# A change to a kernel

A Trainium2 kernel in raw Bass. Each change is traced through the code before it is run; then its result is given, and at the end why.

## The inputs

From the reference program:

~~~python
D_MODEL = 1024
BATCH = 1
SEQ = 512
DEPTH = 4
DEC_BATCH = 1
DEC_SEQ = 32
PAST_LEN = 256
CHUNK = 64
EPS = 1e-6
NEG_INF = -1e30
MIXER_PATTERN = ('gla', 'band_attn', 'rglru')
GLA_HEADS = 4
GLA_DK = D_MODEL // 2 // GLA_HEADS
GLA_DV = D_MODEL // GLA_HEADS
GLA_GATE_RANK = 16
GLA_GATE_TAU = 16.0
GLA_IN = 2 * GLA_HEADS * GLA_DK + 2 * GLA_HEADS * GLA_DV
ATT_HEADS = 16
ATT_DH = D_MODEL // ATT_HEADS
ATT_PREV_CHUNKS = 8
ATT_BAND = ATT_PREV_CHUNKS * CHUNK
ATT_MAX_REL = 128
LRU_WIDTH = ((4 * D_MODEL // 3 + 255) // 256) * 256
LRU_BLOCKS = 16
LRU_BLOCK = LRU_WIDTH // LRU_BLOCKS
CONV_WIDTH = 4
LRU_C = 8.0
D_FF = ((8 * D_MODEL // 3 + 255) // 256) * 256
kernel_name = 'hybrid_streaming_encoder_step'
~~~

The reference program's inputs, by name, type and shape:

~~~text
x_prompt: float32 [1, 512, 1024]
x_sample: float32 [1, 32, 1024]
state_l0_gla: float32 [1, 4, 128, 256]
cache_l1_k: float32 [1, 256, 16, 64]
cache_l1_v: float32 [1, 256, 16, 64]
state_l2_h: float32 [1, 1536]
state_l2_conv: float32 [1, 3, 1536]
state_l3_gla: float32 [1, 4, 128, 256]
l0_norm_mix: float32 [1024]
l0_gla_w_in: float32 [1024, 3072]
l0_gla_w_gate_a: float32 [1024, 16]
l0_gla_w_gate_b: float32 [16, 512]
l0_gla_b_gate: float32 [512]
l0_gla_head_norm: float32 [256]
l0_gla_w_out: float32 [1024, 1024]
l0_norm_ffn: float32 [1024]
l0_ffn_w_in: float32 [1024, 5632]
l0_ffn_w_out: float32 [2816, 1024]
l1_norm_mix: float32 [1024]
l1_att_w_qkv: float32 [1024, 3072]
l1_att_rel_bias: float32 [16, 257]
l1_att_w_out: float32 [1024, 1024]
l1_norm_ffn: float32 [1024]
l1_ffn_w_in: float32 [1024, 5632]
l1_ffn_w_out: float32 [2816, 1024]
l2_norm_mix: float32 [1024]
l2_lru_w_in: float32 [1024, 3072]
l2_lru_conv_w: float32 [4, 1536]
l2_lru_conv_b: float32 [1536]
l2_lru_w_rgate: float32 [16, 96, 96]
l2_lru_b_rgate: float32 [1536]
l2_lru_w_igate: float32 [16, 96, 96]
l2_lru_b_igate: float32 [1536]
l2_lru_lambda: float32 [1536]
l2_lru_w_out: float32 [1536, 1024]
l2_norm_ffn: float32 [1024]
l2_ffn_w_in: float32 [1024, 5632]
l2_ffn_w_out: float32 [2816, 1024]
l3_norm_mix: float32 [1024]
l3_gla_w_in: float32 [1024, 3072]
l3_gla_w_gate_a: float32 [1024, 16]
l3_gla_w_gate_b: float32 [16, 512]
l3_gla_b_gate: float32 [512]
l3_gla_head_norm: float32 [256]
l3_gla_w_out: float32 [1024, 1024]
l3_norm_ffn: float32 [1024]
l3_ffn_w_in: float32 [1024, 5632]
l3_ffn_w_out: float32 [2816, 1024]
final_norm: float32 [1024]
~~~

## The kernel

This version passes the check below. Parts that the changes do not touch are left out, as marked.

~~~python
from contextlib import ExitStack
import concourse.bass as bass
from concourse import mybir
F32 = mybir.dt.float32
F32R = mybir.dt.float32r
U32 = mybir.dt.uint32
ALU = mybir.AluOpType
ACT = mybir.ActivationFunctionType
AX = mybir.AxisListType
ds = bass.ds
P = 128
D_MODEL, SEQ, DEC_SEQ, PAST = 1024, 512, 32, 256
TOK = SEQ + DEC_SEQ
HALF = TOK // 2
XT = D_MODEL // P
EPS = 1e-6
NEG_INF = -1e30
GLA_HEADS, GLA_DK, GLA_DV, GATE_RANK, GATE_TAU = 4, 128, 256, 16, 16.0
CHUNK = 64
NCHUNK = SEQ // CHUNK
QT = SEQ // P
VT = GLA_DV // P
ATT_HEADS, ATT_DH, MAX_REL = 16, 64, 128
PAIRS = ATT_HEADS // 2
REL = 2 * MAX_REL + 1
BT_ROW = SEQ + P
CT = PAST // P
# ... lines 28 to 35 stand in the diff
NGROUP = LT // GT
CPAD = CONV_W - 1
# ... lines 38 to 42 left out
CH = CW // 2
# ... lines 44 to 54 left out
FT = D_FF // P
FH = FT // 2
KMAX = 12
# ... lines 58 to 65 left out
    at, out = 0, {}
# ... lines 67 to 73 left out
MIXERS = ["gla", "att", "lru", "gla"]
MIX_BLOCKS = {"gla": 1 + 6 * GLA_HEADS, "att": 3 * PAIRS, "lru": 2 * LT}
MIX_OUT_K = {"gla": XT, "att": XT, "lru": LT}
# ... lines 77 to 83 stand in the diff
    return base, at
def encoder_step(nc, d, o, layers=4):
    base, total_blocks = schedule(layers)
    stat_of, n_stat = {}, 0
# ... lines 88 to 94 left out
    last = layers - 1
    ctx = ExitStack()
    with ctx:
        def sb(name, shape, dt=F32, c=ctx):
            return c.enter_context(nc.sbuf_tensor(name, shape, dt))
        def sem(name):
            return ctx.enter_context(nc.semaphore(name))
# ... lines 102 to 105 left out
        w_hi = [sb(f"w_hi{s}", [P, KMAX, P], F32R) for s in range(2)]
        w_lo = [sb(f"w_lo{s}", [P, KMAX, P], F32R) for s in range(2)]
        ident = sb("ident", [P, P])
        mean_x = sb("mean_x", [P, 1])
        mean_h = sb("mean_h", [P, P])
        eps = sb("eps", [P, 1])
# ... lines 112 to 116 left out
        rms5 = sb("rms5", [P, QT + 1])
        row_sq = sb("row_sq", [P, QT + 1])
        inv5 = sb("inv5", [P, QT + 1])
        rstd = sb("rstd", [P, TOK])
# ... lines 121 to 137 left out
        def make_gla(a):
# ... lines 139 to 145 left out
            b.update(low=a("gla_low", [2 * GATE_RANK, TOK]), wb=a("gla_wb", [2 * GATE_RANK, GLA_HEADS * GLA_DK]),
# ... lines 147 to 149 left out
                     y_hi=a("gla_y_hi", [P, XT, TOK], F32R))
# ... lines 151 to 166 left out
        def make_lru(a):
            b = {n: a("lru_" + n, [P, GT, CW]) for n in ("xc", "r", "i", "t", "a")}
            b.update(gate=a("lru_gate", [P, GT, TOK]), xp=[a(f"lru_xp{c}", [P, CW + CPAD + 1]) for c in range(2)],
                     gate_w=a("lru_gate_w", [P, 2, len(GATE_LIST), P]),
                     tail=a("lru_tail", [P, 8, LT]), y_hi=a("lru_y_hi", [P, LT, TOK], F32R))
            with ExitStack() as c:
                b["h"] = sb("lru_h", [P, LT, TOK], F32, c)
            b["y_lo"] = a("lru_y_lo", [P, LT, TOK], F32R)
# ... lines 175 to 181 stand in the diff
        aux = [ctx.enter_context(nc.psum_tensor(f"aux{i}", [P, 2, 512], F32)) for i in range(2)]
        A0, A1, A2, A3 = (aux[i // 2][:, i % 2, :] for i in range(4))
        def halves(ap):
            return ap.rearrange("p (a n) -> p a n", a=2)
        def one(t, m, cols=slice(0, TOK), rows=slice(0, P)):
            return t[rows, ds(m, 1), cols].rearrange("p a n -> p (a n)")
        bias_dram = nc.dram_tensor("bias_scratch", (ATT_HEADS, BT_ROW), F32).ap()
        s_vec, s_rel, s_bs = sem("vec_rows_in"), sem("rel_in"), sem("bias_stored")
        s_xr, s_g0 = [sem(f"x_rows_in{t}") for t in range(QT + 1)], sem("first_gain_in")
        s_wz, s_xs, s_x0a, s_rsq = sem("warm_zero"), sem("x_sample"), sem("x_start_act"), sem("row_squares")
# ... lines 192 to 194 left out
        s_hi, s_lo, s_mm, s_free = sem("w_hi"), sem("w_lo"), sem("block_done"), sem("block_read")
        s_xt, s_x0, s_xhi, s_xlo = sem("x_turned"), sem("x_start"), sem("xg_hi"), sem("xg_lo")
        s_xsq, s_xad, s_sq = sem("x_square"), sem("square_added"), sem("squares_summed")
        s_st1, s_rms, s_inv, s_st2, s_rstd = (sem(n) for n in ("mean_mm", "rms", "inv_rms", "inv_spread", "inv_ready"))
        s_sg, s_h, s_hhi, s_hlo = sem("ffn_silu"), sem("ffn_h"), sem("h_hi"), sem("h_lo")
        s_wb, s_gm, s_z, s_abs, s_exp, s_ln, s_mn, s_g, s_b, s_e, s_df, s_ekd = (sem("gla_" + n) for n in (
            "gate_b_in", "gate_mm", "z", "abs", "exp", "ln", "min", "g", "cumsum", "exps", "diff", "exp_kd"))
        s_qe, s_ke, s_kd, s_vtm, s_vte, s_kdm, s_kde, s_atm, s_ate, s_um, s_s, s_om, s_oe, s_sil = (sem("gla_" + n) for n in (
            "qe", "ke", "kd", "v_turned", "v_rows", "kd_turned", "kd_rows", "scores", "masked", "outer", "state",
            "o_mm", "o_read", "silu"))
        s_asm = sem("gla_sample_scores")
        s_at0, s_sin, s_sout, s_hst, s_hrt, s_hn, s_on, s_yv, s_yhi, s_ylo = (sem("gla_" + n) for n in (
            "at_zero", "state_in", "state_out", "head_mean", "head_rms", "head_inv", "o_normed", "y", "y_hi", "y_lo"))
        s_bt = [sem(f"att_bias_in{c}") for c in range(2)]
        s_kc = [sem(f"att_cache_in{c}") for c in range(2)]
        s_btm, s_tm, s_te, s_kvo, s_sm, s_sc, s_p, s_iv, s_pn, s_ptm, s_pte, s_pvm, s_ahi, s_alo = (
# ... lines 211 to 227 stand in the diff
        def heads_at(n):
            return [(h, n - GLA_STEPS * h) for h in range(GLA_HEADS) if 0 <= n - GLA_STEPS * h < 3 * GLA_STEPS]
        def due(n, first, every):
# ... lines 231 to 243 left out
        def gain(name, m):
            return vec_a[:, ds(m + COL_A[name], 1)]
        def norm_after(i, what):
            if what == "mix_out":
                return f"l{i}_norm_ffn"
            return f"l{i + 1}_norm_mix" if i < last else "final_norm"
        def norm_no(i, name):
            if name == "mix_out":
                return stat_of[i, "ffn"]
            return stat_of[i + 1, "mix"] if i < last else stat_of["final"]
        def next_k(i, name):
            n = ORDER.index(name) + 1
            if n < len(ORDER):
                return {"mix_out": MIX_OUT_K[MIXERS[i]], "up0": XT, "down0": FH, "up1": XT, "down1": FH}[ORDER[n]]
            if i == last:
                return None
            return "low" if MIXERS[i + 1] == "gla" else XT
        def split_tiles(i, name):
            return XT * (1 + 2 * i + (name == "down1"))
        X_BANKS = [slot[m // 2][:, m % 2, :] for m in range(4)] + [A0, A1, A2, A3]
# ... lines 264 to 266 left out
        def _(sp):
# ... lines 268 to 278 left out
            def load(b, par, src, kt):
                if not (isinstance(b, int) and b < 2):
                    sp.wait_ge(s_lo, b - 1)
                sp.dma_start(raw[par][:, 0:kt, :], src).then_inc(s_raw[par], 16)
# ... lines 283 to 297 left out
            for i in range(layers):
# ... lines 299 to 331 left out
                elif kind == "att":
                    w = w3(pre + "att_w_qkv")
                    wo_att = w3(pre + "att_w_out")
                    def load_pair(j):
# ... lines 336 to 339 left out
                        for dst, name in ((AT["kc"], "cache_l1_k"), (AT["vc"], "cache_l1_v")):
                            src = d[name].rearrange("a (c p) h e -> (a p) c (h e)", p=P)
                            sp.dma_start(dst[j % 2][:, :, :], src[:, :, j * P:(j + 1) * P]).then_inc(s_kc[j % 2], 16)
                    def store_kv(j):
                        sp.wait_ge(s_te, 3 * j + 3)
                        for n, src in ((4, AT["k_t"]), (5, AT["v_t"])):
                            dst = o[n].rearrange("a (t p) h e -> (a p) t (h e)", p=P)
                            sp.dma_start(dst[:, :, j * P:(j + 1) * P], src[:, 0:QT, :]).then_inc(s_kvo, 16)
                            dst = o[n + 2].rearrange("a t h e -> (a t) (h e)")
                            sp.dma_start(dst[:, j * P:(j + 1) * P], src[0:DEC_SEQ, QT, :]).then_inc(s_kvo, 16)
                    def load_part(n):
# ... lines 351 to 359 stand in the diff
                    sp.wait_ge(s_bs, 16)
# ... lines 361 to 367 stand in the diff
                        if n % 3 == 1 and 1 <= n // 3 - 1 <= PAIRS:
                            store_kv(n // 3 - 2)
# ... lines 370 to 380 left out
                b0, kt = base[i, "mix_out"], MIX_OUT_K[kind]
# ... lines 382 to 385 left out
                if kind == "lru":
                    sp.wait_ge(s_tlr, 1)
                    for n, r0, r1 in ((9, 0, 3), (11, 3, 6), (8, 6, 7), (10, 7, 8)):
                        dst = (o[n][0] if r1 <= 6 else o[n]).rearrange("c (n p) -> (c n) p", p=P)
                        sp.dma_start(dst, LR["tail_rows"][r0 * LT:r1 * LT, :]).then_inc(s_tlo, 16)
                wi, wo = w3(pre + "ffn_w_in"), w3(pre + "ffn_w_out")
                for hf in range(2):
                    b0 = base[i, f"up{hf}"]
                    with sp.Fori(0, FH) as t:
                        for j in range(2):
                            load(b0 + t * 2 + j, (b0 + j) % 2, wi[:, :, ds(t * P + (j * D_FF + hf * FH * P), P)], XT)
                    b0 = base[i, f"down{hf}"]
                    with sp.Fori(0, XT // 2) as m2:
# ... lines 399 to 412 stand in the diff
            act.dma_start(raw[0][:, 0, :].rearrange("p (k n) -> p k n", k=XT), w3("l0_gla_w_gate_a")).then_inc(s_raw[0], 16)
            def split(b, par, kt):
                if kt is None:
                    return
                act.wait_ge(s_raw[par], (b - par) * 8 + 16)
                if not (isinstance(b, int) and b < 2):
                    act.wait_ge(s_mm, b - 1)
                if kt == "low":
                    act.activation(w_hi[par][:, 0:XT, 0:GATE_RANK], raw[par][:, 0, :].rearrange("p (k n) -> p k n", k=XT),
                                   ACT.Copy).then_inc(s_hi, 1)
                else:
                    act.activation(w_hi[par][:, 0:kt, :], raw[par][:, 0:kt, :], ACT.Copy).then_inc(s_hi, 1)
            def xg_split(m, norm):
                act.activation(one(xg_hi, m), one(x, m), ACT.Copy, scale=gain(norm, m)).then_inc(s_xhi, 1)
            def x_square(k, m, par, first=False):
# ... lines 428 to 439 left out
            def stat(k):
                act.wait_ge(s_st1, k)
                act.activation(rms5[:, :], A2[:, 480:481 + QT], ACT.Sqrt, bias=eps[:, 0:1]).then_inc(s_rms, 1)
# ... lines 443 to 573 left out
            def attention(i, b0):
# ... lines 575 to 625 left out
                def step(j, n):
                    if j >= 2 and n < 8:
                        pair_step(j - 2, PAIR_STEPS + n)
                    pair_step(j - 1, n)
                split(b0 + 1, (b0 + 1) % 2, XT)
                stat(stat_of[i, "mix"])
                split(b0 + 2, b0 % 2, XT)
                split(b0 + 3, (b0 + 1) % 2, XT)
                for j in range(1, PAIRS):
# ... lines 635 to 646 stand in the diff
                    act.wait_ge(s_free, b0 + lru_x(n) + 1)
                    act.wait_ge(s_cst, n + 1)
# ... lines 649 to 706 left out
                def step(n):
                    for g, m in groups_at(n):
                        group_step(g, m)
# ... lines 710 to 719 left out
                for n in range(XT * LRU_BLOCKS, XT * LRU_BLOCKS + LRU_PERIOD):
                    if n == XT * LRU_BLOCKS + 1:
                        split(b, b % 2, LT)
# ... lines 723 to 728 stand in the diff
                def two(m2, nxt, ahead=False):
                    for j in range(2):
                        if j or not ahead:
                            split(b0 + m2 * 2 + (j + 1), (p0 + j + 1) % 2, nxt if j else kt)
                        if norm:
                            act.wait_ge(s_free, b0 + m2 * 2 + (j + 1))
# ... lines 735 to 741 stand in the diff
                        two(m2, kt)
                else:
                    with act.Fori(1, XT // 2 - 1) as m2:
                        two(m2, kt)
# ... lines 746 to 752 stand in the diff
                        split(b0 + t * 2 + 1, 1 - b0 % 2, XT)
                        if first and hf == 0:
                            stat(stat_of[i, "ffn"])
                        act.wait_ge(s_free, b0 + t * 2 + 1)
                        act.activation(FF["sg"][:, :], FF["g"][:, :], ACT.Silu).then_inc(s_sg, 1)
                        split(b0 + t * 2 + 2, b0 % 2, nxt)
                        act.wait_ge(s_h, t + (q0 + 1))
                        act.activation(one(FF["h_hi"], t), FF["u"][:, :], ACT.Copy).then_inc(s_hhi, 1)
                    up(0, True, XT)
                    with act.Fori(1, FH - 1) as t:
                        up(t, False, XT)
# ... lines 764 to 775 stand in the diff
            dve.memset(w_lo[1][:, 0:4, :].bitcast(F32), 0.0).then_inc(s_wz, 1)
            dve.memset(mean_x[:, :], 1.0 / D_MODEL)
# ... lines 778 to 782 left out
            dve.memset(eps[:, :], EPS).then_inc(s_cd, 1)
            def split(b, par, kt):
                if kt is None:
                    return
                dve.wait_ge(s_hi, b + 1)
                if kt == "low":
                    dve.tensor_tensor(w_hi[par][:, 0:XT, GATE_RANK:2 * GATE_RANK],
                                      raw[par][:, 0, :].rearrange("p (k n) -> p k n", k=XT),
                                      w_hi[par][:, 0:XT, 0:GATE_RANK].bitcast(F32), ALU.subtract).then_inc(s_lo, 1)
                else:
                    dve.tensor_tensor(w_lo[par][:, 0:kt, :], raw[par][:, 0:kt, :], w_hi[par][:, 0:kt, :].bitcast(F32),
                                      ALU.subtract).then_inc(s_lo, 1)
            def last_square(k):
                dve.wait_ge(s_xsq, XT * k)
                dve.wait_ge(s_xad, (XT - 2) * k)
                dve.tensor_tensor(sq_sum[:, :], sq_sum[:, :], sq_x[(XT - 1) % 2][:, :], ALU.add).then_inc(s_sq, 1)
            def xg_split(m, norm, u):
                dve.wait_ge(s_xhi, u + 1)
                dve.scalar_tensor_tensor(one(xg_lo, m), one(x, m), gain(norm, m), one(xg_hi, m).bitcast(F32),
                                         ALU.mult, ALU.subtract).then_inc(s_xlo, 1)
# ... lines 803 to 806 left out
            def stat(k, dst):
                dve.wait_ge(s_rms, k + 1)
                dve.reciprocal(inv5[:, :], rms5[:, :]).then_inc(s_inv, 1)
                dve.wait_ge(s_st2, k + 1)
                dve.tensor_copy(dst[:, 0:SEQ], A3[:, :])
                dve.tensor_copy(dst[:, SEQ:TOK], A2[:, 0:DEC_SEQ]).then_inc(s_rstd, 1)
                dve.wait_ge(s_rstd, k + 1)
# ... lines 814 to 844 left out
                def step(ins):
                    nonlocal done
                    done += 1
                    ins.then_inc(s_lst, 1)
                    dve.wait_ge(s_lst, done)
# ... lines 850 to 954 left out
                    dve.tensor_tensor(GL["y_lo"][:, m, :], GL["yv"][:, :], GL["y_hi"][:, m, :].bitcast(F32),
                                      ALU.subtract).then_inc(s_ylo, 1)
# ... lines 957 to 999 left out
            def attention(i, b0):
                def take(n):
                    b, (j, part) = b0 + n, (n // 3, n % 3)
                    dst = AT[("q", "k", "v")[part]][j % 2]
                    if j >= 2:
                        dve.wait_ge(s_sm, (j - 1) * 2 * ITEMS)
                        dve.wait_ge(s_tm, (j - 1) * 3)
                    if part:
                        read(b, b % 2, dst[:, :])
                    else:
                        dve.wait_ge(s_mm, b + 1)
                        dve.scalar_tensor_tensor(halves(dst[:, ::-1]), slot[b % 2][:, :, 0:HALF], -ATT_DH ** -0.5,
                                                 halves(rstd[:, :]), ALU.mult, ALU.mult).then_inc(s_free, 1)
# ... lines 1013 to 1035 left out
                    dve.tensor_tensor(AT["y_lo"][:, j, 0:SEQ], A2[:, :], AT["y_hi"][:, j, 0:SEQ].bitcast(F32), ALU.subtract)
                    dve.tensor_tensor(AT["y_lo"][:, j, SEQ:TOK], A3[:, 0:DEC_SEQ],
                                      AT["y_hi"][:, j, SEQ:TOK].bitcast(F32), ALU.subtract).then_inc(s_alo, 1)
# ... lines 1039 to 1045 left out
                def step(j, n):
                    if j >= 2 and n < 8:
                        pair_step(j - 2, PAIR_STEPS + n)
                    pair_step(j - 1, n)
# ... lines 1050 to 1055 left out
                for j in range(1, PAIRS):
                    for n in range(PAIR_STEPS):
                        if n % XT == 0:
# ... lines 1059 to 1071 stand in the diff
                    if part == 0:
                        read(b0 + b, (b0 + b) % 2, LR["gate"][:, n % GT, :])
                        return
                    ps, xp, cut = slot[(b0 + b) % 2], LR["xp"][n % 2], SEQ - HALF
                    dve.wait_ge(s_mm, b0 + b + 1)
# ... lines 1077 to 1090 left out
                def rest(n):
# ... lines 1092 to 1113 left out
                    dve.tensor_tensor(LR["y_lo"][:, n, :], LR["gate"][:, n % GT, :], LR["y_hi"][:, n, :].bitcast(F32),
                                      ALU.subtract).then_inc(s_lylo, 1)
# ... lines 1116 to 1132 left out
                def step(n):
                    for g, m in groups_at(n):
                        group_step(g, m)
# ... lines 1136 to 1149 left out
                take(LRU_BLOCKS - 1)
                b = b0 + LRU_BLOCKS + 1
                for n in range(XT * LRU_BLOCKS, XT * LRU_BLOCKS + LRU_PERIOD):
# ... lines 1153 to 1158 stand in the diff
                def two(m2, nxt, ahead=False):
                    for j in range(2):
# ... lines 1161 to 1163 left out
                        dve.wait_ge(s_mm, b + 1)
                        dve.tensor_tensor(halves(one(x, m)), slot[(p0 + j) % 2][:, :, 0:HALF], halves(one(x, m)),
                                          ALU.add).then_inc(s_free, 1)
                        if norm and isinstance(m, int) and m == XT - 1:
# ... lines 1168 to 1174 stand in the diff
                    two(m2, kt)
# ... lines 1176 to 1182 stand in the diff
                        b, p0 = b0 + t * 2, b0 % 2
                        split(b + 1, 1 - p0, XT)
# ... lines 1185 to 1189 left out
                        dve.wait_ge(s_free, b + 2)
                        dve.wait_ge(s_sg, t + (q0 + 1))
                        dve.tensor_tensor(FF["u"][:, :], FF["sg"][:, :], FF["u"][:, :], ALU.mult).then_inc(s_h, 1)
                        dve.wait_ge(s_hhi, t + (q0 + 1))
                        dve.tensor_tensor(one(FF["h_lo"], t), FF["u"][:, :], one(FF["h_hi"], t).bitcast(F32),
                                          ALU.subtract).then_inc(s_hlo, 1)
                    up(0, True, XT)
                    with dve.Fori(1, FH - 1) as t:
                        up(t, False, XT)
# ... lines 1199 to 1230 stand in the diff
            pe.wait_ge(s_xr[QT], 16)
            for m in range(XT):
# ... lines 1233 to 1248 left out
            def k_step(par, k, kt, hi, lo):
                for w, a, at in ((w_hi, hi, 0), (w_hi, lo, 1), (w_lo, hi, 2)):
                    for hf in range(2):
                        ins = pe.matmul(slot[par][:, hf, 0:HALF], w[par][:, k, :], a[:, k, hf * HALF:(hf + 1) * HALF],
                                        start=(k == 0 and at == 0), stop=(k == kt - 1 and at == 2))
                return ins
# ... lines 1255 to 1261 left out
            def mm_block(b, par, kt, hi, lo, ready=None, hooks={}, between=None, low=False):
# ... lines 1263 to 1275 left out
            def stat_sum(k, mean):
                pe.wait_ge(s_sq, k)
                for t in range(QT + 1):
                    cols = slice(t * P, (t + 1) * P) if t < QT else slice(TOK - P, TOK)
                    ins = pe.matmul(A2[:, 480 + t:481 + t], sq_sum[:, cols], mean[:, 0:1], start=True, stop=True)
                ins.then_inc(s_st1, 1)
            def stat_spread(k):
                pe.wait_ge(s_inv, k + 1)
# ... lines 1284 to 1292 stand in the diff
                mm_block(b0, p0, XT, xg_hi, xg_lo, ready=(s_xlo, lambda n: seen + n + 1), hooks=hooks, low=low)
                if k == 0:
# ... lines 1295 to 1297 left out
            def gla(i, b0):
# ... lines 1299 to 1402 left out
                    def step(k):
                        for h, n in heads_at((b - 1) * XT + k):
                            head_step(h, n)
# ... lines 1406 to 1409 left out
            def attention(i, b0):
# ... lines 1411 to 1487 left out
                def step(j, n):
                    if j >= 2 and n < 8:
                        pair_step(j - 2, PAIR_STEPS + n)
                    pair_step(j - 1, n)
                def part(n, between=None):
                    mm_block(b0 + n, (b0 + n) % 2, XT, xg_hi, xg_lo, between=between)
                first_two(i, b0, stat_of[i, "mix"], XT * 2 * i)
# ... lines 1495 to 1517 stand in the diff
                    pe.wait_ge(s_tap, (CONV_W - 1) * (GT * g + (2 if t == 0 else 3)))
                    if m >= 2 or g:
# ... lines 1520 to 1522 left out
                    if g == 0:
                        pe.wait_ge(s_rstd, stat_of[i, "mix"] + 1)
                    side = [k for k, _ in GATE_TILES[t] if k != t]
                    for hf in range(2):
                        cols = slice(hf * CH, (hf + 1) * CH)
# ... lines 1528 to 1534 left out
                def step(n):
                    for g, rel in groups_at(n):
                        for m, at in enumerate(gate_slots(g)):
                            if rel == at:
                                gate(g, m)
                first_two(i, b0, stat_of[i, "mix"], XT * 2 * i)
                for n in range(2, LRU_BLOCKS):
                    mm_block(b0 + n, (b0 + n) % 2, XT, xg_hi, xg_lo, between=lambda k: step(n * XT + k))
                def tail():
                    pe.wait_ge(s_htail, LT)
# ... lines 1545 to 1550 stand in the diff
                    mm_block(b0, p0, kt, hi, lo, ready=ready)
                    if tail:
                        tail()
                    mm_block(b0 + 1, 1 - p0, kt, hi, lo)
                with pe.Fori(1, XT // 2) as m2:
# ... lines 1556 to 1563 stand in the diff
                        first_two(i, b0, stat_of[i, "ffn"], XT * (2 * i + 1))
                    with pe.Fori(1 if hf == 0 else 0, FH) as t:
# ... lines 1566 to 1585 stand in the diff
            pool.memset(ST["tri_f"][:, :], 1.0).then_inc(s_p0, 1)
            pool.memset(ST["bias_rows"][:, :], -1.0).then_inc(s_p0, 1)
# ... lines 1588 to 1605 left out
            def x_norm_sum(k, stored=()):
                def add(m, par):
# ... lines 1608 to 1641 left out
            def attention(i, b0):
                pool.wait_ge(s_sq, stat_of[i, "mix"])
                for j in range(PAIRS):
                    pool.wait_ge(s_bt[j % 2], (j // 2 + 1) * 16)
                    pool.memset(AT["bias"][j % 2][CHUNK:P, :, SEQ - CHUNK:SEQ], -NEG_INF).then_inc(s_btm, 1)
                return ((s_kvo, 64 * PAIRS),)
# ... lines 1648 to 1659 left out
                    pool.tensor_copy(LR["tail"][:, 0:3, n], xp[:, SEQ:SEQ + CPAD])
                    pool.tensor_copy(LR["tail"][:, 3:6, n], xp[:, CS + DEC_SEQ:CS + DEC_SEQ + CPAD]).then_inc(s_tail, 1)
# ... lines 1662 to 1668 left out
                    pool.tensor_copy(LR["tail"][:, 6, n:n + 1], LR["h"][:, n, SEQ - 1:SEQ])
                    pool.tensor_copy(LR["tail"][:, 7, n:n + 1], LR["h"][:, n, TOK - 1:TOK]).then_inc(s_htail, 1)
# ... lines 1671 to 1710 left out
~~~

## The check

Each version is built for the chip and then run in the instruction-level simulator with its race detector on. The run must end, and the outputs must be finite and agree with the reference within bounds. A version can fail by a data race, a semaphore race, a deadlock, NaN or inf, wrong values, a read of memory that it has not written, or a refusal by the build. The simulator fills memory that was never written with NaN and refuses most reads of bytes that still belong to an earlier tile.

## Change 1, to the kernel above

~~~diff
--- before.py
+++ after.py
@@ -28,8 +28,10 @@
 ITEMS = QT + 1
 ALL, SAMPLE = slice(0, P), slice(P - DEC_SEQ, P)
 PAIR_STEPS = 3 * XT
+WARM_UP = 23
 SUM_AT, SPREAD_AT = 6, 2
-AHEAD = XT - 1
+EARLY = 5
+ATT_OUT = [XT - 1] * EARLY + [EARLY] + [XT] * (XT - EARLY)
 LRU_W, LRU_BLK, CONV_W, LRU_C = 1536, 96, 4, 8.0
 LT = LRU_W // P
 GT = 3
@@ -77,7 +79,7 @@
 def schedule(layers):
     at, base = 0, {}
     for i in range(layers):
-        for name, n in (("mix_in", MIX_BLOCKS[MIXERS[i]]), ("mix_out", XT),
+        for name, n in (("mix_in", MIX_BLOCKS[MIXERS[i]]), ("mix_out", XT if MIXERS[i] != "att" else len(ATT_OUT)),
                         ("up0", 2 * FH), ("down0", XT), ("up1", 2 * FH), ("down1", XT)):
             base[i, name] = at
             at += n
@@ -175,7 +177,8 @@
             b["tail_rows"] = b["a"][0:8 * LT, 0, 0:P]
             return b
         def make_end(a):
-            return dict(y=a("end_y", [P, XT, TOK]), rows=a("end_rows", [P, QT + 1, D_MODEL]))
+            a("end_behind_ffn", [P, 2 * FH * TOK + 3 * TOK])
+            return dict(xf=[a(f"end_xf{c}", [P, TOK]) for c in range(2)], rows=a("end_rows", [P, QT + 1, D_MODEL]))
         ST, FF, GL, AT, LR, EN = (with_region(m) for m in
                                   (make_start, make_ffn, make_gla, make_att, make_lru, make_end))
         slot = [ctx.enter_context(nc.psum_tensor(f"slot{s}", [P, 2, 512], F32)) for s in range(2)]
@@ -211,17 +214,20 @@
             sem("att_" + n) for n in ("bias_masked", "turned", "turned_read", "kv_out", "score_mm",
                                       "score", "prob", "inv_sum", "prob_normed", "prob_turned", "prob_read",
                                       "pv_mm", "y_hi", "y_lo"))
+        s_last, s_lastx = sem("att_last_pair_mm"), sem("att_last_pair_added")
         s_pad, s_gw0, s_gin, s_gelu, s_cst, s_c0, s_tap, s_tail, s_gmm, s_gsg, s_th, s_ta, s_w, s_sqr, s_ix, s_u, s_scan, s_htail = (
             sem("lru_" + n) for n in ("pad", "gate_zero", "gate_in", "gelu", "conv_state", "conv0", "taps", "x_tail",
                                       "gate_mm", "sigmoid", "tanh", "exps", "w", "sqrt", "ix", "u", "scan", "h_tail"))
         s_lyv, s_lyhi, s_lylo, s_tlm, s_tlr, s_tlo, s_le, s_l = (sem("lru_" + n) for n in (
             "y", "y_hi", "y_lo", "tail_turned", "tail_rows", "tail_out", "lam_exp", "lam"))
-        s_yc, s_ym, s_ye0, s_ye1, s_yo, s_lab = (sem(n) for n in ("y_cols", "y_turned", "y_rows_lo", "y_rows_hi", "y_out", "lam_abs"))
+        s_xf, s_ym, s_ye, s_yd, s_ya, s_yo, s_lab = (sem(n) for n in (
+            "end_x_gain", "end_turned", "end_rows", "end_scaled_dve", "end_scaled_act", "y_out", "lam_abs"))
         s_go, s_lst, s_p0, s_tri, s_hp = (sem(n) for n in ("go_ones", "lam_steps", "pool_consts", "tri", "head_square"))
         def one3(t, n, a, b, parts=slice(0, P)):
             return t[parts, ds(n, 1), a:b].rearrange("p a n -> p (a n)")
         ORDER = ["mix_in", "mix_out", "up0", "down0", "up1", "down1"]
-        END_BANKS = ((A0, A1), (slot[0][:, 0, :], slot[0][:, 1, :]))
+        END_BANKS = ((A3, A2), (A0, A1))
+        END_HALVES = (slice(0, D_MODEL // 2), slice(D_MODEL // 2, D_MODEL))
         SCORE_BANK = (A0, A1)
         def item(t):
             return (ALL, (t + 1) * P) if t < QT else (SAMPLE, PAST + DEC_SEQ)
@@ -351,9 +357,13 @@
                         if n < 3 * PAIRS:
                             at = n // 3 * P + n % 3 * D_MODEL
                             load(b0 + n, (b0 + n) % 2, w[:, :, at:at + P], XT)
+                        elif n == 3 * PAIRS + EARLY:
+                            load(b0 + n, (b0 + n) % 2,
+                                 wo_att[:, XT - 1, 0:EARLY * P].rearrange("p (m n) -> p m n", n=P), EARLY)
                         else:
-                            at = (n - 3 * PAIRS) * P
-                            load(b0 + n, (b0 + n) % 2, wo_att[:, :, at:at + P], XT)
+                            m = n - 3 * PAIRS
+                            at, kt = ((m - 1) if m > EARLY else m) * P, ATT_OUT[m]
+                            load(b0 + n, (b0 + n) % 2, wo_att[:, 0:kt, at:at + P], kt)
                     for n in range(3):
                         load_part(n)
                     sp.wait_ge(s_mm, b0 + 1)
@@ -361,7 +371,7 @@
                     load_pair(0)
                     load_part(3)
                     load_pair(1)
-                    for n in range(4, 3 * PAIRS + XT):
+                    for n in range(4, 3 * PAIRS + len(ATT_OUT)):
                         load_part(n)
                         if n % 3 == 0 and 2 <= n // 3 - 1 < PAIRS:
                             load_pair(n // 3 - 1)
@@ -399,14 +409,15 @@
                         for j in range(2):
                             load(b0 + m2 * 2 + j, (b0 + j) % 2,
                                  wo[:, hf * FH:(hf + 1) * FH, ds(m2 * (2 * P) + j * P, P)], FH)
-            for t in range(QT + 1):
-                sp.wait_ge(s_ye0, t + 1)
-                sp.wait_ge(s_ye1, t + 1)
-                if t < QT:
-                    sp.dma_start(o[0][0, t * P:(t + 1) * P, :], EN["rows"][:, t, :]).then_inc(s_yo, 16)
-                else:
-                    sp.dma_start(o[1][0], EN["rows"][0:DEC_SEQ, t, :]).then_inc(s_yo, 16)
-            sp.wait_ge(s_yo, 16 * (QT + 1))
+            y_rows = o[0].rearrange("a (t p) n -> (a p) t n", p=P)
+            for h, cols in enumerate(END_HALVES):
+                sp.wait_ge(s_yd, 3 * (h + 1))
+                sp.dma_start(y_rows[:, 0:3, cols], EN["rows"][:, 0:3, cols]).then_inc(s_yo, 16)
+                sp.wait_ge(s_ya, h + 1)
+                sp.dma_start(y_rows[:, 3:4, cols], EN["rows"][:, 3:4, cols]).then_inc(s_yo, 16)
+            sp.wait_ge(s_ya, 3)
+            sp.dma_start(o[1][0], EN["rows"][SAMPLE, QT, :]).then_inc(s_yo, 16)
+            sp.wait_ge(s_yo, 16 * 5)
         @block.scalar
         def _(act):
             act.dma_start(ST["gain_rows"][P - DEC_SEQ:P - DEC_SEQ + XT, :], d["l0_norm_mix"].rearrange("(c p) -> c p", p=P)).then_inc(s_g0, 16)
@@ -635,12 +646,33 @@
                     for n in range(PAIR_STEPS):
                         if n % XT == 1:
                             b = b0 + 3 * j + n // XT + 1
-                            split(b, b % 2, XT)
+                            split(b, b % 2, XT if b < b0 + 3 * PAIRS else ATT_OUT[0])
                         step(j, n)
-                b = b0 + 3 * PAIRS + 1
-                split(b, b % 2, XT)
-                for n in range(PAIR_STEPS + 8):
+                for n in range(EARLY * (XT - 1)):
+                    if n % (XT - 1) == 1:
+                        split_out(i, b0, n // (XT - 1) + 1)
                     step(PAIRS, n)
+                out = b0 + 3 * PAIRS
+                split_out(i, b0, EARLY + 1)
+                for m in range(EARLY):
+                    if m < EARLY - 1:
+                        act.wait_ge(s_lastx, m + 1)
+                    else:
+                        act.wait_ge(s_free, out + EARLY + 1)
+                    x_done(i, m)
+                    if m == 1:
+                        split_out(i, b0, EARLY + 2)
+                for m in range(EARLY, XT):
+                    if m > EARLY:
+                        split_out(i, b0, m + 2)
+                    act.wait_ge(s_free, out + m + 2)
+                    x_done(i, m)
+            def split_out(i, b0, n):
+                b = b0 + 3 * PAIRS + n
+                split(b, b % 2, ATT_OUT[n] if n < len(ATT_OUT) else next_k(i, "mix_out"))
+            def x_done(i, m):
+                x_square(norm_no(i, "mix_out"), m, m % 2, first=(m == 0))
+                xg_split(m, norm_after(i, "mix_out"))
             def lru(i, b0):
                 def conv0(n):
                     g, j = divmod(n, GT)
@@ -723,6 +755,23 @@
                     step(n)
                 act.wait_ge(s_tlm, 1)
                 act.activation(LR["tail_rows"], A0[0:8 * LT, 0:P], ACT.Copy).then_inc(s_tlr, 1)
+            def end_rows(m):
+                main, rest = END_BANKS[m % 2]
+                act.wait_ge(s_ym, m + 1)
+                act.activation(EN["rows"][:, 0:QT, m * P:(m + 1) * P], main.rearrange("p (t n) -> p t n", n=P), ACT.Copy)
+                act.activation(EN["rows"][SAMPLE, QT, m * P:(m + 1) * P], rest[SAMPLE, 0:P], ACT.Copy).then_inc(s_ye, 1)
+            def last_project(i, b0, kt):
+                act.activation(rms5[:, 0:1], eps[:, 0:1], ACT.Sqrt)
+                for m in range(XT):
+                    if m < XT - 1:
+                        split(b0 + m + 1, (b0 + m + 1) % 2, kt)
+                    if m:
+                        end_rows(m - 1)
+                    act.wait_ge(s_free, b0 + m + 1)
+                    x_square(stat_of["final"], m, m % 2, first=(m == 0))
+                    if m >= 2:
+                        act.wait_ge(s_ym, m - 1)
+                    act.activation(EN["xf"][m % 2][:, :], one(x, m), ACT.Copy, scale=gain("final_norm", m)).then_inc(s_xf, 1)
             def project_out(i, name, b0, kt):
                 p0 = b0 % 2
                 norm = None if name == "down0" else norm_after(i, name)
@@ -735,7 +784,7 @@
                             x_square(norm_no(i, name), m2 * 2 + j, j, first=(isinstance(m2, int) and m2 + j == 0))
                         if norm and norm != "final_norm":
                             xg_split(m2 * 2 + j, norm)
-                ahead = name == "mix_out" and MIXERS[i] in ("att", "lru")
+                ahead = name == "mix_out" and MIXERS[i] == "lru"
                 two(0, kt, ahead)
                 if norm and norm_no(i, name) == 1:
                     for m2 in range(1, XT // 2 - 1):
@@ -746,7 +795,8 @@
                 two(XT // 2 - 1, next_k(i, name))
             for i in range(layers):
                 {"gla": gla, "att": attention, "lru": lru}[MIXERS[i]](i, base[i, "mix_in"])
-                project_out(i, "mix_out", base[i, "mix_out"], MIX_OUT_K[MIXERS[i]])
+                if MIXERS[i] != "att":
+                    project_out(i, "mix_out", base[i, "mix_out"], MIX_OUT_K[MIXERS[i]])
                 for hf in range(2):
                     b0, q0 = base[i, f"up{hf}"], (2 * i + hf) * FH
                     def up(t, first, nxt):
@@ -764,12 +814,18 @@
                     up(FH - 1, False, FH)
                     if i == 0 and hf == 0:
                         decay_abs()
-                    project_out(i, f"down{hf}", base[i, f"down{hf}"], FH)
+                    if i == last and hf == 1:
+                        last_project(i, base[i, "down1"], FH)
+                    else:
+                        project_out(i, f"down{hf}", base[i, f"down{hf}"], FH)
             stat(stat_of["final"])
-            for t in range(QT + 1):
-                rows = P if t < QT else DEC_SEQ
-                act.wait_ge(s_ym, 2 * t + 1)
-                act.activation(EN["rows"][0:rows, t, 0:512], END_BANKS[t % 2][0][0:rows, :], ACT.Copy).then_inc(s_ye0, 1)
+            end_rows(XT - 1)
+            act.wait_ge(s_inv, stat_of["final"] + 1)
+            act.wait_ge(s_ye, XT)
+            for h, cols in enumerate(END_HALVES):
+                act.activation(EN["rows"][:, 3, cols], EN["rows"][:, 3, cols], ACT.Copy, scale=inv5[:, 3:4]).then_inc(s_ya, 1)
+            act.activation(EN["rows"][SAMPLE, QT, :], EN["rows"][SAMPLE, QT, :], ACT.Copy,
+                           scale=inv5[SAMPLE, QT:QT + 1]).then_inc(s_ya, 1)
         @block.vector
         def _(dve):
             dve.memset(w_lo[0][:, 0, :].bitcast(F32), 0.0)
@@ -1059,13 +1115,49 @@
                             take(3 * j + n // XT - 1)
                         if n % XT == 2:
                             b = b0 + 3 * j + n // XT + 1
-                            split(b, b % 2, XT)
+                            split(b, b % 2, XT if b < b0 + 3 * PAIRS else ATT_OUT[0])
                         step(j, n)
-                take(3 * PAIRS - 1)
-                b = b0 + 3 * PAIRS + 1
-                split(b, b % 2, XT)
-                for n in range(PAIR_STEPS + 8):
+                for n in range(EARLY * (XT - 1)):
+                    b, k = n // (XT - 1), n % (XT - 1)
+                    if k == 0 and b == 0:
+                        take(3 * PAIRS - 1)
+                    elif k == 0:
+                        add_out(b0, b - 1, b - 1)
+                    if k == 2:
+                        split_out(i, b0, b + 1)
                     step(PAIRS, n)
+                add_out(b0, EARLY - 1, EARLY - 1)
+                split_out(i, b0, EARLY + 1)
+                out = b0 + 3 * PAIRS
+                for m in range(EARLY):
+                    if m < EARLY - 1:
+                        dve.wait_ge(s_last, m + 1)
+                    else:
+                        dve.wait_ge(s_mm, out + EARLY + 1)
+                    dve.tensor_tensor(halves(one(x, m)), slot[(out + EARLY + m) % 2][:, :, 0:HALF], halves(one(x, m)),
+                                      ALU.add).then_inc(s_lastx if m < EARLY - 1 else s_free, 1)
+                    if m == 3:
+                        x_done(i, 0)
+                x_done(i, 1)
+                split_out(i, b0, EARLY + 2)
+                for m in range(2, EARLY):
+                    x_done(i, m)
+                for m in range(EARLY, XT):
+                    if m > EARLY:
+                        split_out(i, b0, m + 2)
+                    add_out(b0, m + 1, m)
+                    x_done(i, m)
+            def add_out(b0, n, m):
+                b = b0 + 3 * PAIRS + n
+                dve.wait_ge(s_mm, b + 1)
+                dve.tensor_tensor(halves(one(x, m)), slot[b % 2][:, :, 0:HALF], halves(one(x, m)), ALU.add).then_inc(s_free, 1)
+            def split_out(i, b0, n):
+                b = b0 + 3 * PAIRS + n
+                split(b, b % 2, ATT_OUT[n] if n < len(ATT_OUT) else next_k(i, "mix_out"))
+            def x_done(i, m):
+                if m == XT - 1:
+                    last_square(norm_no(i, "mix_out"))
+                xg_split(m, norm_after(i, "mix_out"), m + split_tiles(i, "mix_out"))
             def lru(i, b0):
                 def take(b):
                     part, n = LRU_ORDER[b]
@@ -1153,6 +1245,14 @@
                     if n == XT * LRU_BLOCKS + 7:
                         split(b, b % 2, LT)
                     step(n)
+            def last_project(i, b0, kt):
+                for m in range(XT):
+                    if m < XT - 1:
+                        split(b0 + m + 1, (b0 + m + 1) % 2, kt)
+                    dve.wait_ge(s_mm, b0 + m + 1)
+                    dve.tensor_tensor(halves(one(x, m)), slot[(b0 + m) % 2][:, :, 0:HALF], halves(one(x, m)),
+                                      ALU.add).then_inc(s_free, 1)
+                last_square(stat_of["final"])
             def project_out(i, name, b0, kt):
                 p0 = b0 % 2
                 norm = None if name == "down0" else norm_after(i, name)
@@ -1168,7 +1268,7 @@
                             last_square(norm_no(i, name))
                         if norm and norm != "final_norm":
                             xg_split(m, norm, m + split_tiles(i, name))
-                ahead = name == "mix_out" and MIXERS[i] in ("att", "lru")
+                ahead = name == "mix_out" and MIXERS[i] == "lru"
                 if ahead:
                     two(0, kt, True)
                 with dve.Fori(1 if ahead else 0, XT // 2 - 1) as m2:
@@ -1176,7 +1276,8 @@
                 two(XT // 2 - 1, next_k(i, name))
             for i in range(layers):
                 {"gla": gla, "att": attention, "lru": lru}[MIXERS[i]](i, base[i, "mix_in"])
-                project_out(i, "mix_out", base[i, "mix_out"], MIX_OUT_K[MIXERS[i]])
+                if MIXERS[i] != "att":
+                    project_out(i, "mix_out", base[i, "mix_out"], MIX_OUT_K[MIXERS[i]])
                 for hf in range(2):
                     b0, q0 = base[i, f"up{hf}"], (2 * i + hf) * FH
                     def up(t, first, nxt):
@@ -1199,32 +1300,31 @@
                     up(FH - 1, False, FH)
                     if i == 0 and hf == 0:
                         decays_of_lru()
-                    project_out(i, f"down{hf}", base[i, f"down{hf}"], FH)
-            stat(stat_of["final"], rstd)
-            for m in range(XT):
-                dve.scalar_tensor_tensor(EN["y"][:, m, :], x[:, m, :], gain("final_norm", m), rstd[:, :],
-                                         ALU.mult, ALU.mult).then_inc(s_yc, 1)
-            for t in range(QT + 1):
-                rows = P if t < QT else DEC_SEQ
-                dve.wait_ge(s_ym, 2 * t + 2)
-                dve.tensor_copy(EN["rows"][0:rows, t, 512:1024], END_BANKS[t % 2][1][0:rows, :]).then_inc(s_ye1, 1)
+                    if i == last and hf == 1:
+                        last_project(i, base[i, "down1"], FH)
+                    else:
+                        project_out(i, f"down{hf}", base[i, f"down{hf}"], FH)
+            dve.wait_ge(s_rms, stat_of["final"] + 1)
+            dve.reciprocal(inv5[:, :], rms5[:, :]).then_inc(s_inv, 1)
+            dve.wait_ge(s_inv, stat_of["final"] + 1)
+            for h, cols in enumerate(END_HALVES):
+                dve.wait_ge(s_ye, (h + 1) * (XT // 2))
+                for t in range(3):
+                    dve.tensor_scalar(EN["rows"][:, t, cols], EN["rows"][:, t, cols], inv5[:, t:t + 1], None,
+                                      ALU.mult).then_inc(s_yd, 1)
         @block.tensor
         def _(pe):
             def turn(out, in_, at=0):
                 rows = slice(at, at + in_.shape[0])
                 return pe.transpose(out, in_, ident[rows, rows])
             pe.wait_ge(s_wz, 1)
-            for n in range(8):
-                pe.matmul(X_BANKS[n % 4][:, 0:HALF], w_lo[0][:, 0, :], w_lo[1][:, 0:4, :].rearrange("p k n -> p (k n)")[:, 0:HALF],
-                          start=True, stop=True)
-            for n in range(8):
-                pe.matmul(X_BANKS[n % 4], w_lo[0][:, 0, :], w_lo[1][:, 0:4, :].rearrange("p k n -> p (k n)"), start=True, stop=True)
-            for n in range(8):
-                pe.matmul(X_BANKS[4 + n // 4][32 * (n % 4):32 * (n % 4) + 32, :], w_lo[0][:, 0, 0:32].bitcast(F32),
-                          w_lo[1][:, 0:4, :].rearrange("p k n -> p (k n)").bitcast(F32), start=True, stop=True)
+            zeros = w_lo[1][:, 0:4, :].rearrange("p k n -> p (k n)")
+            for n in range(WARM_UP):
+                pe.matmul(X_BANKS[n % 4][:, 0:HALF], w_lo[0][:, 0, :], zeros[:, 0:HALF], start=True, stop=True)
             for n in range(6):
-                pe.matmul(X_BANKS[n % 4][:, 0:HALF], w_lo[0][:, 0, :], w_lo[1][:, 0:4, :].rearrange("p k n -> p (k n)")[:, 0:HALF],
-                          start=True, stop=True)
+                pe.matmul(X_BANKS[n % 4], w_lo[0][:, 0, :], zeros, start=True, stop=True)
+            for n in range(4):
+                pe.matmul(X_BANKS[n % 4][:, 0:P], w_lo[0][:, 0, :], zeros[:, 0:P], start=True, stop=True)
             pe.wait_ge(s_cp, 1)
             pe.wait_ge(s_g0, 16)
             turn(A3[:, XT * DEC_SEQ:XT * DEC_SEQ + XT], ST["gain_rows"][P - DEC_SEQ:P - DEC_SEQ + XT, :], P - DEC_SEQ)
@@ -1284,9 +1384,8 @@
                 if k == 0:
                     pe.wait_ge(s_vc, 4)
                 for t in range(QT):
-                    pe.matmul(A3[:, t * P:(t + 1) * P], inv5[:, t:t + 1].broadcast_to([P, P]), ident[:, :], start=True, stop=True)
-                pe.matmul(A2[:, 0:DEC_SEQ], inv5[SAMPLE, QT:QT + 1].broadcast_to([DEC_SEQ, P]),
-                          ident[SAMPLE, SAMPLE], start=True, stop=True).then_inc(s_st2, 1)
+                    turn(A3[:, t * P:(t + 1) * P], inv5[:, t:t + 1].broadcast_to([P, P]))
+                turn(A2[:, 0:DEC_SEQ], inv5[SAMPLE, QT:QT + 1].broadcast_to([DEC_SEQ, P]), P - DEC_SEQ).then_inc(s_st2, 1)
             def first_two(i, b0, k, seen, low=False):
                 p0 = b0 % 2
                 hooks = {SUM_AT: lambda: stat_sum(k, mean_x)} if k else {}
@@ -1495,23 +1594,37 @@
                 part(2)
                 for n in range(3, 3 * PAIRS):
                     part(n, lambda k: step(n // 3, n % 3 * XT + k))
-                b = b0 + 3 * PAIRS
-                for m in range(2):
-                    pe.wait_ge(s_lo, b + m + 1)
-                    pe.wait_ge(s_free, b + m - 1)
-                for k in range(AHEAD):
-                    pe.wait_ge(s_alo, k + 1)
-                    for m in range(2):
-                        k_step((b + m) % 2, k, XT, AT["y_hi"], AT["y_lo"])
-                        step(PAIRS, 2 * k + m)
-                for n in range(2 * AHEAD, PAIR_STEPS + 8):
-                    step(PAIRS, n)
-                pe.wait_ge(s_alo, XT)
-                for m in range(2):
-                    for k in range(AHEAD, XT):
-                        ins = k_step((b + m) % 2, k, XT, AT["y_hi"], AT["y_lo"])
-                    ins.then_inc(s_mm, 1)
-                return AT["y_hi"], AT["y_lo"], None
+                out = b0 + 3 * PAIRS
+                for n, kt in enumerate(ATT_OUT):
+                    b = out + n
+                    pe.wait_ge(s_lo, b + 1)
+                    pe.wait_ge(s_free, b - 1)
+                    if n == EARLY:
+                        pe.wait_ge(s_alo, XT)
+                        for m in range(EARLY):
+                            if m == 1:
+                                pe.wait_ge(s_free, b)
+                            if m >= 2:
+                                pe.wait_ge(s_lastx, m - 1)
+                            ins = last_pair((b + m) % 2, b % 2, m)
+                            ins.then_inc(s_last if m < EARLY - 1 else s_mm, 1)
+                        continue
+                    if n == EARLY + 1:
+                        pe.wait_ge(s_lastx, EARLY - 1)
+                    for k in range(kt):
+                        if n == 0:
+                            pe.wait_ge(s_alo, k + 1)
+                        ins = k_step(b % 2, k, kt, AT["y_hi"], AT["y_lo"])
+                        if k == kt - 1:
+                            ins.then_inc(s_mm, 1)
+                        if n < EARLY:
+                            step(PAIRS, n * (XT - 1) + k)
+            def last_pair(par, wp, m):
+                for w, a, n in ((w_hi, AT["y_hi"], 0), (w_hi, AT["y_lo"], 1), (w_lo, AT["y_hi"], 2)):
+                    for hf in range(2):
+                        ins = pe.matmul(slot[par][:, hf, 0:HALF], w[wp][:, m, :], a[:, XT - 1, hf * HALF:(hf + 1) * HALF],
+                                        start=(n == 0), stop=(n == 2))
+                return ins
             def lru(i, b0):
                 def gate(g, m):
                     t, w = m // 2, m % 2
@@ -1545,6 +1658,19 @@
                     pe.wait_ge(s_tail, LT)
                     turn(A0[0:8 * LT, 0:P], LR["tail"][:, :, :].rearrange("p c n -> p (c n)")).then_inc(s_tlm, 1)
                 return LR["y_hi"], LR["y_lo"], (s_lylo, lambda n: n + 1), tail
+            def end_turn(m):
+                main, rest = END_BANKS[m % 2]
+                pe.wait_ge(s_xf, m + 1)
+                if m >= 2:
+                    pe.wait_ge(s_ye, m - 1)
+                for t in range(QT):
+                    turn(main[:, t * P:(t + 1) * P], EN["xf"][m % 2][:, t * P:(t + 1) * P])
+                turn(rest[:, 0:P], EN["xf"][m % 2][:, TOK - P:TOK]).then_inc(s_ym, 1)
+            def last_project(b0, q0):
+                for m in range(XT):
+                    mm_block(b0 + m, (b0 + m) % 2, FH, FF["h_hi"], FF["h_lo"],
+                             ready=(s_hlo, lambda n: q0 + n + 1) if m == 0 else None,
+                             between=lambda k: end_turn(m - 1) if m and k == 7 else None)
             def project_out(b0, kt, hi, lo, ready, tail=None):
                 p0 = b0 % 2
                 if ready:
@@ -1556,8 +1682,11 @@
                     mm_block(b0 + m2 * 2, p0, kt, hi, lo)
                     mm_block(b0 + m2 * 2 + 1, 1 - p0, kt, hi, lo)
             for i in range(layers):
-                hi, lo, ready, *tail = {"gla": gla, "att": attention, "lru": lru}[MIXERS[i]](i, base[i, "mix_in"])
-                project_out(base[i, "mix_out"], MIX_OUT_K[MIXERS[i]], hi, lo, ready, *tail)
+                if MIXERS[i] == "att":
+                    attention(i, base[i, "mix_in"])
+                else:
+                    hi, lo, ready, *tail = {"gla": gla, "lru": lru}[MIXERS[i]](i, base[i, "mix_in"])
+                    project_out(base[i, "mix_out"], MIX_OUT_K[MIXERS[i]], hi, lo, ready, *tail)
                 for hf in range(2):
                     b0 = base[i, f"up{hf}"]
                     if hf == 0:
@@ -1566,20 +1695,13 @@
                         mm_block(b0 + t * 2, b0 % 2, XT, xg_hi, xg_lo)
                         mm_block(b0 + t * 2 + 1, 1 - b0 % 2, XT, xg_hi, xg_lo)
                     q0 = (2 * i + hf) * FH
-                    project_out(base[i, f"down{hf}"], FH, FF["h_hi"], FF["h_lo"], (s_hlo, lambda n: q0 + n + 1))
+                    if i == last and hf == 1:
+                        last_project(base[i, "down1"], q0)
+                    else:
+                        project_out(base[i, f"down{hf}"], FH, FF["h_hi"], FF["h_lo"], (s_hlo, lambda n: q0 + n + 1))
+            pe.wait_ge(s_ye, XT - 1)
             stat_sum(stat_of["final"], mean_x)
-            stat_spread(stat_of["final"])
-            pe.wait_ge(s_yc, XT)
-            pe.wait_ge(s_free, total_blocks)
-            for t in range(QT + 1):
-                rows, cols = (P, slice(t * P, (t + 1) * P)) if t < QT else (DEC_SEQ, slice(SEQ, TOK))
-                if t >= 2:
-                    pe.wait_ge(s_ye0, t - 1)
-                    pe.wait_ge(s_ye1, t - 1)
-                for half in range(2):
-                    for c in range(4):
-                        ins = turn(END_BANKS[t % 2][half][0:rows, c * P:(c + 1) * P], EN["y"][:, 4 * half + c, cols])
-                    ins.then_inc(s_ym, 1)
+            end_turn(XT - 1)
         @block.gpsimd
         def _(pool):
             pool.memset(ident[:, :], 0.0).then_inc(s_p0, 1)
~~~

### Trace

1. Inventory, in diff order.
 - Constants: `ATT_OUT = [7]*5 + [5] + [8]*3`, nine entries. `schedule` gives the attention output nine blocks. `make_end` gets a spacer, `xf` and `rows`.
 - Semaphores: `s_last`, `s_lastx`, `s_xf`, `s_ye`, `s_yd` and `s_ya` are added. `END_BANKS` becomes (A3,A2),(A0,A1).
 - SP: attention loads use `ATT_OUT`; the final stores become five DMAs.
 - ACT and DVE: new attention tail, `last_project`, and final scaling of rows by `inv5`.
 - PE: new warm-up, `stat_spread` by transposes, `last_pair`, `end_turn`, `last_project`.

2. Does an odd block count break parity? FH = 11. Layer 0 has 25+8+22+8+22+8 = 93 blocks, so attention has b0 = 93 and out = 117, and up0 moves from 125 to 126. LRU moves from 185 to 186 and the last GLA from 277 to 278. The printed users take forms such as `b0 % 2`, `(b0 + j) % 2` or `b % 2`. GLA already ran at base 0 and at 277. `(b - par) * 8 + 16` still counts 16 per load of one parity. No constant parity is visible.

3. Loads. Block 117+5 = 122 takes `wo_att[:, XT - 1, 0:EARLY * P]` as [128,5,128], one k-tile for outputs 0..4. Blocks 0..4 take k 0..6. Blocks 6..8 take eight k-tiles at columns (m-1)·128 = 640, 768, 896. Each output tile receives all eight contractions once. n = 32 triggers neither a pair load nor a store. `store_kv(7)` stands at n = 28, before block 122's load, and waits for turned tiles. The PE can pass its first five output blocks without that later load.

4. Slots and weights in the tail.
 - `last_pair` m = 0 uses slot 122%2 = 0. The PE waited `s_free` ≥ 121, so block 120 is read.
 - m = 1 uses slot 1 after `s_free` ≥ 122, so block 121 is read.
 - m = 2, 3, 4 wait for `s_lastx` 1, 2, 3, each the reader of the same slot.
 - Block 123 in slot 1 waits for `s_lastx` ≥ 4, covering m = 3.
 - Block 124 in slot 0 waits for `s_free` ≥ 123, which the m = 4 addition raises.
 - Weights of block 122 are replaced by the split of 124, which waits `s_mm` ≥ 123. Only m = 4 raises that. Block 122 therefore counts once in each of `s_mm` and `s_free`.

5. Does DVE add to x[m] twice without an order? x[0] is written with `s_free` = 118. The second addition waits `s_last` ≥ 1, issued after the PE saw `s_free` ≥ 121. For m = 1..4 the PE saw 122. Both additions are ordered, and `start=(n == 0)` in `last_pair` opens a fresh sum.

6. Cycle among ACT, DVE and PE after the steps? DVE adds m = 0..3, then `x_done(i, 0)` needs ACT's `s_xhi`. ACT first performs split 123 (needs `s_mm` ≥ 122), then m = 0 on `s_lastx` ≥ 1. DVE then adds m = 4 and does `x_done(i, 1)`, which ACT does before split 124. ACT split 124 needs `s_mm` 123, and the PE's m = 4 needs only `s_lastx` 3. Block 126 is split on both engines at m = 7 with `next_k`. The sequence advances. The xg_lo read of x[m] is ordered through ACT's wait.

7. Steps interleaved with output blocks. All three engines now run 35 steps where 32 were run; indices 32..34 reach unprinted `pair_step` bodies. At block 117, k = 6, the PE waits `s_alo` ≥ 7 after its steps 0..5, so pair 6 has had indices up to 29. DVE reaches `add_out(b0, 0, 0)` at n = 7 before step 7, so pair 6 has had indices up to 30 there. If pair 6's `y_lo`, or a PE product it needs, stood at a later index, the engines would stop. The old PE waited for `s_alo` 7 after step 11, so it gives no proof. The index is in left-out lines; this remains open. Trip n = 14: `add_out(1)` needs the PE through step 12 only, and DVE has done step 13, so no reverse demand appears. n = 28 has the same shape for block 3.

8. Warm-up. The removed loop zeroed A0 and A1. Is that data needed? The printed names show the start turning x through `X_BANKS`, though its body is partly left out. The new matmuls read the two memset tiles after `s_wz`; w_lo[0]'s memset precedes it on DVE. Output widths 272, 512 and 128 fit a bank.

9. `stat_spread`: transposing a broadcast [128,128] gives out[i,j] = inv5[j,t], the same spread. The sample turn has in_ [32,128], ident[96:128,96:128], out [128,32]; the operands start at partition 96 alike.

10. End region. The spacer is (22+3)·544 floats = 54400 bytes, matching h_hi, h_lo, g, u and sg. `xf` adds 4352 and `rows` 20480: 79232 bytes. LRU's region already holds 26112 twice plus five [3,CW] tiles and more, so the maximum is unlikely to grow. `make_ffn` is not printed, so its order and extras are not provable.

11. `last_project` by hand.
 - m = 0: DVE adds block 0, ACT writes xf[0], `s_xf` = 1.
 - Block 1, k = 7: `end_turn(0)` writes A3 and A2.
 - ACT at m = 1 splits block 2, runs `end_rows(0)`, then waits for the block-1 addition.
 - m = 2 overwrites xf[0] after `s_ym` ≥ 2, above the needed 1.
 - `end_turn(2)` waits `s_ye` ≥ 1 before reusing A3/A2.
 - Block m's split is issued in ACT trip m-1, needing only `s_mm` for block m-2 and `s_ym` ≥ m-1, already met in block m-1. No cycle.
 - The PE then waits `s_ye` ≥ 7 before `stat_sum` uses A2[480:485], so `end_rows(6)` has read A2; `end_turn(7)` uses A0/A1 beside ACT's A2 read, in different banks.

12. Sample rows: columns 416..543 turn into partitions 0..127, so partitions 96..127 are tokens 512..543, matching `SAMPLE` and inv5's fifth column. Scaling by 1/rms after the gain is the same product.

13. Final stores. DVE scales rows 0..2 of half 0 after `s_ye` ≥ 4, half 1 after 8; SP waits `s_yd` 3, then 6. ACT scales row 3 after `s_inv` and its own `s_ye` ≥ 8; `s_ya` reaches 1, 2, 3. Five DMAs give 80. `inv5` is waited for by both readers. The early Sqrt into rms5[:,0:1] is overwritten by `stat`.

14. Weighing. No printed line yields a fault. The open places are the `s_alo` ≥ 7 wait of step 7, which would deadlock, and FFN's unseen layout, which would race. The riskiest new access is slot reuse in `last_pair`, closed by `pe.wait_ge(s_lastx, m - 1)`. A pass is the likelier forecast, deadlock the main alternative.

Verdict before the run: it passes the check (chance of passing: 80 in 100).

### Result

The version passed the check.

## Why change 1 passed

A near version failed with a data race:

~~~text
PsumBankConflict: PSUM bank conflict (core 0): Activation READ(aux1) and the earlier PE WRITE(aux1) both use PSUM bank 6, partitions 0-31, and nothing orders them: the earlier instruction is PE instruction #20366 and engine Activation is only synchronized with PE instructions through #20361.
Prior Instruction I-19121 :  PE Matmult out=[dt.float32@aux1_set:[[1024, 128], [1, 128]]] in=[dt.float32@ident_set:[[128, 128], [1, 128]], dt.float32@end_xf1_set+416:[[544, 128], [1, 128]]] start_tensor_calc=True stop_tensor_calc=True is_transpose=True tile_size=(128, 128) tile_position=(0, 0)  update:S[end_turned]++1
[cut]
~~~

From that version to this one:

~~~diff
--- before.py
+++ after.py
@@ -227,5 +227,5 @@
             return t[parts, ds(n, 1), a:b].rearrange("p a n -> p (a n)")
         ORDER = ["mix_in", "mix_out", "up0", "down0", "up1", "down1"]
-        END_BANKS = ((A0, A1), (A3, A2))
+        END_BANKS = ((A3, A2), (A0, A1))
         END_HALVES = (slice(0, D_MODEL // 2), slice(D_MODEL // 2, D_MODEL))
         SCORE_BANK = (A0, A1)
@@ -822,4 +822,5 @@
             end_rows(XT - 1)
             act.wait_ge(s_inv, stat_of["final"] + 1)
+            act.wait_ge(s_ye, XT)
             for h, cols in enumerate(END_HALVES):
                 act.activation(EN["rows"][:, 3, cols], EN["rows"][:, 3, cols], ACT.Copy, scale=inv5[:, 3:4]).then_inc(s_ya, 1)
@@ -1699,4 +1700,5 @@
                     else:
                         project_out(base[i, f"down{hf}"], FH, FF["h_hi"], FF["h_lo"], (s_hlo, lambda n: q0 + n + 1))
+            pe.wait_ge(s_ye, XT - 1)
             stat_sum(stat_of["final"], mean_x)
             end_turn(XT - 1)
~~~

The easiest place to break was bank A2 at the very end. `stat_sum` writes columns 480 to 484 of A2 and ACT's `stat` reads `A2[:, 480:481 + QT]` after waiting only for `s_st1`. The PE goes straight on to `end_turn(XT - 1)`, which waits for `s_xf` and `s_ye` but not for that read.

In the near version 7 % 2 = 1 selected `(A3, A2)`. Four transposes into A3 and one into A2 follow `stat_sum`. That fits the message: ACT was synchronized through #20361, and the fifth later PE instruction, #20366, writes aux1 from `end_xf1` and raises `end_turned`. The ACT instruction itself is cut from the message, but `stat` is the read that fits: it follows `s_st1`, raised by the last matmul of `stat_sum`, while `end_rows(XT - 1)` waits for the `s_ym` that #20366 raises. Different columns do not help, because the Trainium skill's PSUM page makes the conflict one of bank and quadrant.

Now `END_BANKS = ((A3, A2), (A0, A1))` sends m = 7 to A0 and A1, so no transpose follows the statistics into A2. The swap puts m = 6 on A3 and A2, and `pe.wait_ge(s_ye, XT - 1)` makes `end_rows(6)` finish reading before `stat_sum` writes. The new order without that wait was not run. The deciding rule is bank-level ordering, from the skill page and the message.

On a chip. No chip run of this version is shown, and a pass in the simulator leaves that open.

The trace in hindsight. The forecast was right. Step 11 decided it: it followed the `s_ye` ≥ 7 wait and placed `end_turn(7)` in A0 and A1 beside ACT's A2 read. Step 14 nevertheless named `last_pair` as the riskiest access.

Step 11 is false once. Its "after `s_ym` ≥ 2, above the needed 1" holds: the explicit wait at m = 2 is only for 1, but `end_rows(1)` earlier in that trip has already waited for 2. The false part is "needing only `s_mm` for block m-2 and `s_ym` ≥ m-1": the split comes first in trip m-1, so only `s_ym` ≥ m-2 precedes it, met in block m-2.

Steps 7, 8 and 10 rested on left-out lines. The pass settles their doubts for the simulator: no deadlock at `s_alo` 7, and no reported race from the start banks or the FFN layout.

To carry over. When output turns share PSUM with a statistic, take the last trip's parity and check that the bank it picks is not one another engine still reads, by bank and not by column. After swapping the banks, check the preceding trip's read against the statistic's write as well.
